# A change to a kernel

A Trainium2 kernel in Tile. Each change is traced through the code before it is run; then its result is given, and at the end why.

## The inputs

From the reference program:

~~~python
D_MODEL = 1024
BATCH = 1
SEQ = 256
DEPTH = 2
D_CONV = D_MODEL // 2
D_POOL = D_MODEL // 2
CONV_K = 31
POOL_WINDOWS = (2, 4, 8, 16)
N_POOL_GROUPS = len(POOL_WINDOWS)
POOL_GROUP = D_POOL // N_POOL_GROUPS
POOL_OUT_GROUP = D_MODEL // N_POOL_GROUPS
N_BRANCHES = 2
D_IN = 2 * D_CONV + D_POOL + N_BRANCHES * D_MODEL
N_EXPERT_GROUPS = 4
EXPERTS_PER_GROUP = 8
N_EXPERTS = N_EXPERT_GROUPS * EXPERTS_PER_GROUP
TOP_K = 2
D_EXPERT = D_MODEL // 4
N_MOD = 6
EPS = 1e-6
kernel_name = "hybrid_conformer_pool_hmoe_adaln"
_drawn_inputs = setup_inputs
def setup_inputs(seed: int = 0) -> dict:
    key = jax.random.key(seed)
    ks = jax.random.split(key, 24)
    f32 = jnp.float32
    nrm = lambda k, shape, scale: (jax.random.normal(k, shape, f32) * scale)
    return {
        "x": nrm(ks[0], (BATCH, SEQ, D_MODEL), 1.0),
        "c": nrm(ks[1], (BATCH, D_MODEL), 1.0),
        "mixer_norm_g": 1.0 + nrm(ks[2], (DEPTH, D_MODEL), 0.05),
        "w_ada": nrm(ks[3], (DEPTH, D_MODEL, N_MOD * D_MODEL), 0.5 * D_MODEL ** -0.5),
        "b_ada": nrm(ks[4], (DEPTH, N_MOD * D_MODEL), 0.02),
        "w_in": nrm(ks[5], (DEPTH, D_MODEL, D_IN), D_MODEL ** -0.5),
        "conv_w": nrm(ks[6], (DEPTH, CONV_K, D_CONV), CONV_K ** -0.5),
        "conv_b": nrm(ks[7], (DEPTH, D_CONV), 0.02),
        "conv_ln_g": 1.0 + nrm(ks[8], (DEPTH, D_CONV), 0.05),
        "conv_ln_b": nrm(ks[9], (DEPTH, D_CONV), 0.02),
        "w_conv_out": nrm(ks[10], (DEPTH, D_CONV, D_MODEL), D_CONV ** -0.5),
        "b_conv_out": nrm(ks[11], (DEPTH, D_MODEL), 0.02),
        "pool_w": nrm(ks[12], (DEPTH, N_POOL_GROUPS, POOL_GROUP, POOL_OUT_GROUP), POOL_GROUP ** -0.5),
        "pool_scale": 1.0 + nrm(ks[13], (DEPTH, D_MODEL), 0.1),
        "w_out": nrm(ks[14], (DEPTH, D_MODEL, D_MODEL), D_MODEL ** -0.5),
        "ffn_norm_g": 1.0 + nrm(ks[15], (DEPTH, D_MODEL), 0.05),
        "w_router_group": nrm(ks[16], (DEPTH, D_MODEL, N_EXPERT_GROUPS), D_MODEL ** -0.5),
        "b_router_group": nrm(ks[17], (DEPTH, N_EXPERT_GROUPS), 0.01),
        "w_router_expert": nrm(ks[18], (DEPTH, D_MODEL, N_EXPERTS), D_MODEL ** -0.5),
        "b_router_expert": nrm(ks[19], (DEPTH, N_EXPERTS), 0.01),
        "w_expert_gate": nrm(ks[20], (DEPTH, N_EXPERTS, D_MODEL, D_EXPERT), D_MODEL ** -0.5),
        "w_expert_up": nrm(ks[21], (DEPTH, N_EXPERTS, D_MODEL, D_EXPERT), D_MODEL ** -0.5),
        "w_expert_down": nrm(ks[22], (DEPTH, N_EXPERTS, D_EXPERT, D_MODEL), D_EXPERT ** -0.5),
        "final_norm_g": 1.0 + nrm(ks[23], (D_MODEL,), 0.05),
    }
def setup_inputs(seed=0):
    import zlib
    import numpy as np
    out = dict(_drawn_inputs(seed))
    spreads = {}
    factors = {'mixer_norm_g': 2.668,
     'conv_b': 5.169,
     'conv_ln_g': 3.905,
     'conv_ln_b': 7.336,
     'b_conv_out': 6.111,
     'b_router_group': 25.222,
     'b_router_expert': 19.291}
    for name, (base, spread) in spreads.items():
        noise = np.random.default_rng([zlib.crc32(name.encode()), seed]).standard_normal(out[name].shape)
        drawn = base * np.exp(spread * noise) if base else spread * noise
        out[name] = __import__('jax').numpy.asarray(drawn.astype(out[name].dtype))
    for name, factor in factors.items():
        out[name] = (out[name] * factor).astype(out[name].dtype)
    return out
~~~

## The kernel

This version passes the check below. Parts that the changes do not touch are left out, as marked.

~~~python
from contextlib import ExitStack
import concourse.bass as bass
import concourse.tile as tile
from concourse import mybir
from concourse._compat import with_exitstack
F32 = mybir.dt.float32
F32R = mybir.dt.float32r
BF = mybir.dt.bfloat16
I32 = mybir.dt.int32
U32 = mybir.dt.uint32
AF = mybir.ActivationFunctionType
OP = mybir.AluOpType
AX = mybir.AxisListType
E = mybir.EngineType
PSUM = bass.MemoryType.PSUM
P = 128
D = 1024
KC = D // P
SEQ = 256
TT = SEQ // P
DEPTH = 2
DCONV = 512
CONV_K = 31
WINDOWS = (2, 4, 8, 16)
NG = 4
EPG = 8
NE = NG * EPG
DE = 256
EPS = 1e-6
CAP = 64
SPC = 256
NCHUNK = SEQ * 2 // SPC
LAST = SEQ * 2 - CAP
RING = 14
SPARE = {"X0": ("mixers", 84), "wh": ("mixers", 84), "hT": ("mixers", 24), "bigA": ("routed", 84), "bigB": ("routed", 84)}
RC = 8 + NE
BIG = 3.0e38
LEAD = 2
START = {0: ((0, 0), 0, 1, 4, 2, 5, 3, 6, 7, (0, 1), (1, 0), (1, 1)),
         1: ((0, 0), (0, 1), 0, 1, 4, 2, 5, 3, 6, 7, (1, 0), (1, 1))}
DIV_DVE = {0, 1, 2, 3}
FILL = (12, 24)
TAPS1, TAPS2 = 7, 6
ON_DVE = {2, 4, 6, 8, 30, 32, 34, 35, 36, 38}
@with_exitstack
def trunk(ctx, tc, x, c, mixer_norm_g, w_ada, b_ada, w_in, conv_w, conv_b, conv_ln_g, conv_ln_b,
          w_conv_out, b_conv_out, pool_w, pool_scale, w_out, ffn_norm_g,
          w_router_group, b_router_group, w_router_expert, b_router_expert,
          w_expert_gate, w_expert_up, w_expert_down, final_norm_g, out):
    nc = tc.nc
    cst = ctx.enter_context(tc.tile_pool(name="cst", bufs=1))
    ring = ctx.enter_context(tc.tile_pool(name="ring", bufs=RING))
    work = ctx.enter_context(tc.tile_pool(name="work", bufs=1))
    two = ctx.enter_context(tc.tile_pool(name="two", bufs=2))
    psA = ctx.enter_context(tc.tile_pool(name="psA", bufs=2, space=PSUM))
    psB = ctx.enter_context(tc.tile_pool(name="psB", bufs=2, space=PSUM))
    psT = ctx.enter_context(tc.tile_pool(name="psT", bufs=1, space=PSUM))
    psD = ctx.enter_context(tc.tile_pool(name="psD", bufs=3, space=PSUM))
    def pa(shape):
        return psA.tile(shape, F32, name="pa", tag="pa")
    def pb(shape):
        return psB.tile(shape, F32, name="pb", tag="pb")
    def pt(shape):
        return psT.tile(shape, F32, name="pt", tag="pt")
    def pd(shape):
        return psD.tile(shape, F32, name="pd", tag="pd")
    stream = []
    tiles = {}
    small = []
    held = {}
    spare = {}
    finished = set()
    state = {"issued": 0, "mixers": -1, "routed": -1}
    def plan(key, src, shape, q=None):
        stream.append((key, src, shape, q))
    def trickle():
        if small:
            dst, src = small.pop(0)
            nc.sync.dma_start(out=dst, in_=src)
    def room(key, q):
        if sum(k not in finished for k in held) < RING:
            held[key] = 1
            return ring.tile([P, 2048], F32, name="wt", tag="wt")
        if q is not None:
            for tag, (when, last) in SPARE.items():
                if state[when] >= key[1] and q < last and spare.get(tag) in (None, *finished):
                    spare[tag] = key
                    return work.tile([P, 2048], F32, name="wx", tag=tag)
    def issue():
        while state["issued"] < len(stream):
            key, src, (a, b), q = stream[state["issued"]]
            t = room(key, q)
            if t is None:
                return
            v = t[:, :a * b].rearrange("p (a b) -> p a b", b=b)
            if isinstance(src, tuple):
                v = v.rearrange("p (i k) h -> p i k h", i=2)
                for i, sr in enumerate(src):
                    nc.sync.dma_start(out=v[:, i], in_=sr)
            else:
                nc.sync.dma_start(out=v, in_=src)
            tiles[key] = v
            state["issued"] += 1
            trickle()
    def need(*keys):
        return [tiles[k] for k in keys]
    def done(key):
        finished.add(key)
        issue()
    def plan_ada(l, m, part=range(4)):
        v = w_ada[l].rearrange("(p k) n -> p k n", k=KC)
        for i in part:
            plan(("ada", l, m, i), v[:, 2 * i:2 * i + 2, m * D:(m + 1) * D], (2, D))
    def plan_in(l, g):
        v = w_in[l].rearrange("(p k) n -> p k n", k=KC)
        for i in range(2):
            if g < 2:
                c = g * 512 + i * 256
                yield ("in", l, g, i), v[:, :, c:c + 256], (KC, 256)
            else:
                yield ("in", l, g, i), v[:, 4 * i:4 * i + 4, g * 512:(g + 1) * 512], (4, 512)
    def plan_out(l):
        for nm, w, n in (("co", w_conv_out, 2), ("wo", w_out, 4)):
            v = w[l].rearrange("(j p) n -> p j n", p=P)
            for i in range(n):
                plan((nm, l, i), v[:, 2 * i:2 * i + 2, :], (2, D))
# ... lines 127 to 145 left out
    late = {l: [(l, 3), (l, 4)] for l in range(DEPTH)}
    post = {0: [(0, 5), (1, 0), (1, 1)], 1: [(1, 5)]}
    for l in range(DEPTH):
        for a in pre[l]:
# ... lines 150 to 162 left out
        plan_out(l)
        for a in post[l]:
            plan_ada(*a)
        for e in range(0, NE, 2):
            plan_pair(l, e)
    cT = cst.tile([P, KC], F32, name="cT")
    nc.scalar.dma_start(out=cT, in_=c[0].rearrange("(p k) -> p k", k=KC))
    xs = cst.tile([P, TT, D], F32, name="xs")
    for tt in range(TT):
        nc.scalar.dma_start(out=xs[:, tt, :], in_=x[0, tt * P:(tt + 1) * P, :])
    idc = cst.tile([P, P + 4], F32, name="idc")
    ident = idc[:, 2:P + 2]
    ones = cst.tile([P, P], F32, name="ones")
    tri = cst.tile([P, P], BF, name="tri")
    onesb = cst.tile([P, P], BF, name="onesb")
    Q = cst.tile([P, 2, P], F32, name="Q")
    jmp = work.tile([P, P], I32, name="jmp", tag="xn")
# ... lines 180 to 187 left out
    io64 = cst.tile([P, NE], F32, name="io64")
    ioq = cst.tile([P, NE // 2, 2], F32, name="ioq")
    iob = cst.tile([P, NE // 2], F32, name="iob")
    iog = cst.tile([P, NG, EPG], F32, name="iog")
    io32 = cst.tile([P, NE], F32, name="io32")
    io256 = cst.tile([P, SPC], F32, name="io256")
# ... lines 194 to 200 left out
    mhalf = cst.tile([P, 2], F32, name="mhalf")
    nc.vector.memset(mhalf, -0.5)
    deps = cst.tile([P, 1], F32, name="deps")
    nc.vector.memset(deps, EPS)
    rc16 = cst.tile([P, 4, 16], F32, name="rc16")
    io16 = cst.tile([P, 16], F32, name="io16")
# ... lines 207 to 211 left out
    cact = cst.tile([P, KC], F32, name="cact")
    cb = cst.tile([P, KC, 32], F32, name="cb")
    nc.scalar.activation(cact, cT, AF.Silu)
    nc.vector.tensor_copy(cb, cact[:, :, None].to_broadcast([P, KC, 32]))
    L = [{} for _ in range(DEPTH)]
    def small_ada(l):
        s = L[l]
        s["bcol"] = cst.tile([P, 6, KC], F32, name=f"bcol{l}")
        small.append((s["bcol"], b_ada[l].rearrange("(m p k) -> p m k", p=P, k=KC)))
        for nm, v in (("mg", mixer_norm_g), ("fg", ffn_norm_g)):
            s[nm] = cst.tile([P, KC], F32, name=f"{nm}{l}")
            small.append((s[nm], v[l].rearrange("(p k) -> p k", k=KC)))
        for nm in ("A1", "B1", "A2", "B2"):
            s[nm] = cst.tile([P, KC], F32, name=f"{nm}{l}")
    def small_mix(l):
        s = L[l]
        rt = work.tile([P, 2 * P + D], F32, name="rows", tag="hT")
# ... lines 229 to 239 left out
        s["wr"] = wr = work.tile([P, KC, RC], F32, name="wr")
# ... lines 241 to 243 left out
        s["br"] = work.tile([P, RC], F32, name="br")
# ... lines 245 to 248 left out
    def vec_cols(l):
        s = L[l]
        p = pt([P, 2, P])
        for i in range(2):
            nc.tensor.transpose(p[:, i, :], s["rows"][:, i, :], ident)
        col = work.tile([P, 152], F32, name="cols")
        nc.vector.tensor_copy(col[:, :124], p[:, 0, :124])
        nc.vector.tensor_copy(col[:, 124:], p[:, 1, :28])
        s["cw"] = col[:, :124].rearrange("p (k j) -> p k j", j=4)
        s["cb"], s["lg"], s["lb"] = (col[:, i:i + 4] for i in (124, 128, 132))
        s["bo"], s["ps"] = (col[:, i:i + 8] for i in (136, 144))
    def halves(v, h):
        return v.rearrange("p (m k) -> p m k", k=KC)[:, :, 4 * h:4 * h + 4]
    pending = []
    def flush(keep=None):
        held = []
        while pending:
            m, f = pending.pop(0)
            if m == keep:
                held.append((m, f))
            else:
                f()
        pending.extend(held)
    def ada_gen(l, m):
        s = L[l]
        row = m in (2, 5)
        ps = pd([P, 512])
        for i in range(4):
            w, = need(("ada", l, m, i))
            for a in range(2):
                for h in range(2):
                    j = 64 * h + 32 * a
                    nc.tensor.matmul(ps[j:j + 32, :], cb[:, 2 * i + a, :], halves(w[:, a, :], h),
                                     start=i == 0, stop=i == 3)
                    yield
            done(("ada", l, m, i))
        part = two.tile([P, 512], F32, name="part", bufs=3)
        nc.scalar.copy(part, ps)
        def bias(eng):
            pv = part.rearrange("p (m k) -> p m k", k=4)
            for h in range(2):
                r = slice(64 * h, 64 * h + 1)
                eng.tensor_tensor(pv[r], pv[r], halves(s["brow"][r], h), op=OP.add)
        if m == 2:
            bias(nc.gpsimd)
        def fin():
            if row:
                if m == 5:
                    bias(nc.vector)
                s["g1" if m == 2 else "g2"] = g = work.tile([P, D], F32, name="gb")
                for h in range(2):
                    p = pd([P, 512])
                    nc.tensor.matmul(p, Q[:, h, :], part, start=True, stop=True)
                    nc.scalar.copy(halves(g, h), p)
                return
            p = (pt if m in (0, 3) else pd)([P, 4, P])
            pk = part.rearrange("p (m k) -> p k m", k=4)
            for k in range(4):
                nc.tensor.transpose(p[:, k, :], pk[:, k, :], ident)
            nm = {0: "B1", 1: "A1", 3: "B2", 4: "A2"}[m]
            nc.vector.tensor_reduce(out=s[nm].rearrange("p (h k) -> p k h", h=2),
                                    in_=p[:, :, ::32].rearrange("p k (h a) -> p k h a", h=2), axis=AX.X, op=OP.add)
            nc.vector.tensor_tensor(s[nm], s[nm], s["bcol"][:, m, :], op=OP.add)
            if nm[0] == "A":
                nc.vector.scalar_tensor_tensor(s[nm], s[nm], 1.0, s["mg" if nm == "A1" else "fg"],
                                               op0=OP.add, op1=OP.mult)
        pending.append((m, fin))
    def square(tt, h, dst, ss):
        hs = slice(h * 512, (h + 1) * 512)
        nc.scalar.activation(dst[:, hs], xs[:, tt, hs], AF.Square, scale=float(D) ** -0.5, accum_out=ss[:, h:h + 1])
    def rms_scale(tt, ss):
        sm = two.tile([P, 1], F32, name="sm")
        nc.vector.scalar_tensor_tensor(sm, ss[:, 0:1], ss[:, 1:2], deps, op0=OP.add, op1=OP.add)
        rs = two.tile([P, 1], F32, name="rs", bufs=4)
        nc.gpsimd.tensor_tensor(rs, sm, mhalf[:, :1], op=OP.pow)
        return rs
    def mm3(o, ah, al, bh, bl, start, stop):
        nc.tensor.matmul(o, ah, bh, start=start, stop=False, skip_group_check=True)
        nc.tensor.matmul(o, ah, bl, start=False, stop=False, skip_group_check=True)
        nc.tensor.matmul(o, al, bh, start=False, stop=stop, skip_group_check=True)
    def mixer(l, mix, norm, g1):
        s = L[l]
        xn, rss = norm
        hT = [work.tile([P, KC, SEQ], F32R, name="hhl", tag=t) for t in ("bigA", "bigB")]
# ... lines 333 to 335 left out
        def transpose_x():
            hps.extend((pa, pb)[kp % 2]([P, 2, SEQ]) for kp in range(4))
            for tt in range(TT):
                v = xn[:, tt, :].rearrange("p (m k) -> p k m", k=KC)
                for k in range(KC):
                    nc.tensor.transpose(hps[k // 2][:, k % 2, tt * P:(tt + 1) * P], v[:, k, :], ident)
        def modulate(kp):
            if kp % 2 == 0:
                st["ft"] = (mix, work)[kp // 2].tile([P, 4, SEQ], F32, name="hf", tag=("acc", "t1")[kp // 2])
            f = st["f", kp] = st["ft"][:, 2 * (kp % 2):2 * (kp % 2) + 2, :]
            for kk in range(2):
                k = 2 * kp + kk
                if kp == 1:
                    nc.scalar.activation(f[:, kk, :], hps[kp][:, kk, :], AF.Identity, bias=s["B1"][:, k:k + 1],
                                         scale=s["A1"][:, k:k + 1])
                else:
                    nc.vector.tensor_scalar(f[:, kk, :], hps[kp][:, kk, :], s["A1"][:, k:k + 1], s["B1"][:, k:k + 1],
                                            op0=OP.mult, op1=OP.add)
        def divide(kp):
            f = st["f", kp]
            ks = slice(2 * kp, 2 * kp + 2)
            nc.scalar.copy(hT[0][:, ks, :], f)
            eng = nc.vector if kp in DIV_DVE else nc.gpsimd
            eng.tensor_tensor(hT[1][:, ks, :], f, hT[0][:, ks, :].bitcast(F32), op=OP.subtract)
        vpad = work.tile([P, 4, 30 + SEQ], F32, name="vpad")
        upad = work.tile([P, 4, 16 + SEQ], F32, name="upad", tag="gb")
# ... lines 362 to 365 left out
        bufs = [tuple(work.tile([P, 2, 1024], F32R, name=nm, tag=tag) for nm, tag in pair)
                for pair in ((("whi0", "wh"), ("wlo0", "wl0")), (("whi1", "xn"), ("wlo1", "wl1")))]
        sp = {}
        def do_split(n, hf):
            if n >= len(seq):
                return
            w = tiles[seq[n]]
            b = w.shape[2] // 2
            if n == 19 and hf == 0:
                bufs.append(tuple(work.tile([P, 2, 1024], F32R, name=nm, tag=tag)
# ... lines 376 to 384 left out
        def mms(n, hf, between=None):
# ... lines 386 to 390 left out
            else:
                if n % 2 == 0 and hf == 0:
                    st["ps"] = [(pa, pb)[bp]([P, 2, SEQ]) for bp in range(2)]
                cols, ks = 2, range(4 * (n % 2), 4 * (n % 2) + 4)
            for c in range(cols):
                o = st["ps"][0][:, hf, :] if n < 4 else st["ps"][hf][:, c, :]
                bank = hf if n < 4 else c
                for k in ks:
                    kk = k - ks[0]
                    cs = slice(c * P, (c + 1) * P)
                    mm3(o, hi[:, kk, cs], lo[:, kk, cs], hT[0][:, k, :], hT[1][:, k, :],
                        k == 0 and bank == 0, k == KC - 1)
                if between and c == 0:
                    between()
        def evac(n):
# ... lines 406 to 423 left out
        def conv(q):
            c = 0 if q < 4 else min(TAPS1 * (q - 4), 26) if q < 8 else 26 + TAPS2 * (q - 8)
            d = 0 if q < 4 else min(TAPS1 * (q - 3), 26) if q < 8 else 26 + TAPS2 * (q - 7)
            for t, j in taps[c:26 if q == 7 else d]:
                src = vpad[:, j, t:t + SEQ]
                w = s["cw"][:, t, j:j + 1]
                if t == 0 and j % 2 == 0:
                    cacc.append(pd([P, 2, SEQ]))
                a = cacc[j // 2][:, j % 2, :]
# ... lines 433 to 438 left out
        def pw_of(i):
            return st["pw"][:, 3:7] if i % 2 else st["pw"][:, 0:4]
        def pool_sum(i):
            if i == 0:
                st["pw"] = work.tile([P, 7, n16], F32, name="pw", tag="hT")
            prev = pw_of(i - 1) if i else upad
            d = 1 << i
            lo = (1, 3, 7, 16)[i]
            nc.gpsimd.tensor_tensor(pw_of(i)[:, i:, lo:], prev[:, i:, lo:], prev[:, i:, lo - d:n16 - d], op=OP.add)
        def pool_mean(i):
            if i == 0:
                st["pooled"] = work.tile([P, 4, SEQ], F32, name="pooled", tag="t1")
            nc.scalar.activation(st["pooled"][:, i, 16:], pw_of(i)[:, i, 32:], AF.Copy, scale=1.0 / WINDOWS[i])
        def pool_diff():
            v = st["pooled"]
            for i in range(4):
                nc.gpsimd.tensor_tensor(v[:, i, :16], pw_of(i)[:, i, 16:32], rc16[:, i, :], op=OP.mult)
            nc.gpsimd.tensor_tensor(v, v, upad[:, :, 16:], op=OP.subtract)
        def pool_out(m2):
            pw = tiles["pw", l]
            p = (pt if m2 % 2 else pd)([P, 2, SEQ])
            for q in range(2):
                nc.tensor.matmul(p[:, q, :], pw[:, m2, q * P:(q + 1) * P], st["pooled"][:, m2, :],
                                 start=True, stop=True)
            for q in range(2):
                m = 2 * m2 + q
                nc.vector.scalar_tensor_tensor(st["mixed"][:, m, :], p[:, q, :], s["ps"][:, m:m + 1],
                                               st["mixed"][:, m, :], op0=OP.mult, op1=OP.mult)
        def total(src):
            t = two.tile([P, 2, SEQ], F32, name="lt", tag="part", bufs=3)
            nc.vector.tensor_tensor(t, src[:, :2, :], src[:, 2:, :], op=OP.add)
            nc.vector.tensor_tensor(t[:, 0, :], t[:, 0, :], t[:, 1, :], op=OP.add)
            return t[:, 0, :]
        def ln_a():
            t = total(acc)
            pm = pd([P, SEQ])
            nc.tensor.matmul(pm, ones, t, start=True, stop=True)
            nc.vector.scalar_tensor_tensor(acc, pm[:, None, :].to_broadcast([P, 4, SEQ]), -1.0 / DCONV, acc,
                                           op0=OP.mult, op1=OP.add)
            sq = work.tile([P, 4, SEQ], F32, name="sq", tag="vpad")
            nc.scalar.activation(sq, acc, AF.Square)
            st["sq"] = total(sq)
        def ln_b():
# ... lines 482 to 485 left out
            ve = two.tile([P, TT], F32, name="ve")
            nc.vector.tensor_scalar(ve, pv, 1.0 / DCONV, EPS, op0=OP.mult, op1=OP.add)
            rs = two.tile([P, TT], F32, name="rs2")
            nc.gpsimd.tensor_tensor(rs, ve, mhalf, op=OP.pow)
            rb = work.tile([P, TT, P], F32, name="rb", tag="vpad")
# ... lines 491 to 493 left out
        def ln_c():
# ... lines 495 to 498 left out
            ah = work.tile([P, 4, SEQ], F32R, name="ah", tag="vpad")
            al = work.tile([P, 4, SEQ], F32R, name="al", tag="t1")
# ... lines 501 to 507 left out
        with tc.manual_schedule(engines={E.PE, E.DVE, E.Activation, E.Pool}):
# ... lines 509 to 516 left out
            sg = work.tile([P, 4, SEQ], F32, name="sg", tag="t1")
            acc = mix.tile([P, 4, SEQ], F32, name="acc")
            for n in range(14):
                if n == 6:
                    st["mixed"] = work.tile([P, 8, SEQ], F32, name="mixed", tag="X0")
                if n == 11:
                    st["ga"] = work.tile([P, 8, SEQ], F32, name="ga", tag="hT")
                for hf in range(2):
                    mms(n, hf, ln_b if (n, hf) == (13, 1) else None)
                    if n == 0 and hf == 1:
                        vec_cols(l)
                    if n == 13:
# ... lines 529 to 536 left out
                    conv(2 * n + hf)
                    if hf == 0 and 7 <= n <= 10:
                        pool_mean(n - 7)
                    do_split(n + 2, hf)
                    if hf == 0 and 6 <= n <= 9:
                        pool_sum(n - 6)
                    if (n, hf) == (10, 1):
# ... lines 544 to 547 left out
                if n % 2:
                    flush(2 if n < 11 else None)
                if n == 0:
                    for _ in g1:
                        pass
                if n == 7 and l + 1 < DEPTH:
                    small_ada(l + 1)
            for _ in lates:
                pass
            mhl = [work.tile([P, 8, SEQ], F32R, name="mhl", tag=t) for t in ("bigA", "bigB")]
            ah, al = st["ah"], st["al"]
            cps = [(pa if q % 2 == 0 else pb)([P, 2, SEQ]) for q in range(4)]
            mt4 = mix.tile([P, 4, SEQ], F32, name="mt4", tag="acc")
            def mixed_a(m2):
                for q in (2 * m2, 2 * m2 + 1):
                    t = mt4[:, q % 4, :]
                    nc.vector.scalar_tensor_tensor(t, cps[q // 2][:, q % 2, :], s["bo"][:, q:q + 1], st["ga"][:, q, :],
                                                   op0=OP.add, op1=OP.mult)
                    nc.gpsimd.tensor_tensor(t, st["mixed"][:, q, :], t, op=OP.add)
            def mixed_b(m2):
                for q in (2 * m2, 2 * m2 + 1):
                    t = mt4[:, q % 4, :]
                    nc.scalar.copy(mhl[0][:, q, :], t)
                    nc.vector.tensor_tensor(mhl[1][:, q, :], t, mhl[0][:, q, :].bitcast(F32), op=OP.subtract)
            for i in range(2):
                for m in range(8):
                    hi, lo = sp[14 + i, m // 4]
                    ms = slice(m % 4 * P, (m % 4 + 1) * P)
                    for jj in range(2):
                        j = 2 * i + jj
                        mm3(cps[m // 2][:, m % 2, :], hi[:, jj, ms], lo[:, jj, ms], ah[:, j, :], al[:, j, :],
                            j == 0 and m % 2 == 0, j == 3)
                    if i == 1 and m % 2:
                        mixed_a(m // 2)
                        if m > 1:
# ... lines 583 to 585 left out
                if i == 0:
                    flush()
            ps = [[pd([P, 512]), pd([P, 512])], [pd([P, 512]), pt([P, 512])]]
            def out_mm(i, tt, hs=range(2)):
                ts = slice(tt * P, (tt + 1) * P)
                for h in hs:
                    hi, lo = sp[16 + i, h]
                    for mm in range(2):
                        m = 2 * i + mm
                        mm3(ps[tt][h], mhl[0][:, m, ts], mhl[1][:, m, ts], hi[:, mm, :], lo[:, mm, :], m == 0, m == 7)
            def out_add(tt, hs=range(2)):
                for h in hs:
                    hs = slice(h * 512, (h + 1) * 512)
                    t = two.tile([P, 512], F32, name="ot", tag="part", bufs=3)
                    nc.vector.tensor_tensor(t, ps[tt][h], s["g1"][:, hs], op=OP.mult)
                    nc.vector.tensor_tensor(xs[:, tt, hs], xs[:, tt, hs], t, op=OP.add)
# ... lines 602 to 610 left out
            router_prep(l)
        return out_mm, out_add
    def router_prep(l):
        s = L[l]
        b2 = work.tile([P, KC, RC], F32, name="b2", tag="t1")
        nc.vector.tensor_tensor(b2, s["wr"], s["B2"][:, :, None].to_broadcast([P, KC, RC]), op=OP.mult)
        b2s = two.tile([P, RC], F32, name="b2s", bufs=1)
        nc.vector.tensor_reduce(out=b2s, in_=b2.rearrange("p k e -> p e k"), axis=AX.X, op=OP.add)
        p = pd([P, RC])
        nc.tensor.matmul(p, ones, b2s, start=True, stop=True)
        s["lb2"] = work.tile([P, RC], F32, name="lb2")
        nc.vector.tensor_tensor(s["lb2"], p, s["br"], op=OP.add)
        nc.vector.tensor_tensor(s["wr"], s["wr"], s["A2"][:, :, None].to_broadcast([P, KC, RC]), op=OP.mult)
    def route(l, moe, out_mm, out_add):
        s = L[l]
        xT = work.tile([P, KC, SEQ], F32, name="xT", tag="wl1")
        xhl = [work.tile([P, TT, D], F32R, name="xhl", tag=t) for t in ("bigA", "bigB")]
        scr = work.tile([P, TT, D], F32, name="scr", tag="xn")
        rtile = work.tile([P, 4 * (30 + SEQ)], F32, name="rtile", tag="vpad")
        rtop = [0]
        def rt(name, shape, dt=F32):
            n = 1
            for d in shape[1:]:
                n *= d
            w = n // 2 if dt == BF else n
            v = rtile[:, rtop[0]:rtop[0] + w]
            rtop[0] += w
            if dt != F32:
                v = v.bitcast(dt)
            return v.rearrange(*{2: ("p a -> p a",), 3: ("p (a b) -> p a b",), 4: ("p (a b c) -> p a b c",)}[len(shape)],
                               **dict(zip("abc"[:len(shape) - 2], shape[1:-1])))
        lg = rt("lg", [P, TT, RC])
        gm = rt("gm", [P, TT, 8])
        gx = rt("gx", [P, TT, 8], U32)
        gi = rt("gi", [P, TT])
        pen = rt("pen", [P, TT, NE])
        lm = rt("lm", [P, TT, NE])
        em = rt("em", [P, TT, 8])
        ex = rt("ex", [P, TT, 8], U32)
        ei = rt("ei", [P, TT, 2])
        O = rt("O", [P, TT, 2, NE])
        O12 = rt("O12", [P, TT, NE], BF)
        L12 = rt("L12", [P, TT, NE], BF)
        ov = rt("ov", [P, TT, NE])
        px = rt("px", [P, TT, NE])
        po = rt("po", [P, TT, 2, NE])
        pk = rt("pk", [P, TT, 2])
        code = rt("code", [P, 2, TT, 2])
        so = rt("so", [P, NE])
        si = rt("si", [P, NE], I32)
        G2 = work.tile([P, 2, TT, SPC], F32R, name="G2", tag="t1")
        rss = []
        gens = [ada_gen(*a) for a in post[l]]
        def fill(n):
            while n and gens:
                if next(gens[0], 0) == 0:
                    gens.pop(0)
                else:
                    n -= 1
        sss = [two.tile([P, 2], F32, name="ss") for _ in range(TT)]
        tps, rps = {}, {}
        def trans(tt):
            v = xs[:, tt, :].rearrange("p (m k) -> p k m", k=KC)
            tps[tt] = [pa([P, 4, P]), pb([P, 4, P])]
            for h in range(2):
                for kk in range(4):
                    nc.tensor.transpose(tps[tt][h][:, kk, :], v[:, 4 * h + kk, :], ident)
        def evac(tt):
            ts = slice(tt * P, (tt + 1) * P)
            nc.scalar.copy(xT[:, :4, ts], tps[tt][0])
            nc.vector.tensor_copy(xT[:, 4:, ts], tps[tt][1])
        def split(tt, h):
            hs = slice(4 * h, 4 * h + 4)
            x = xs[:, tt, :].rearrange("p (m k) -> p k m", k=KC)[:, hs]
            hi, lo = (t[:, tt, :].rearrange("p (k m) -> p k m", k=KC)[:, hs] for t in xhl)
            return x, hi, lo
        def xn_hi(tt, h):
            x, hi, _ = split(tt, h)
            if tt and h:
                nc.vector.tensor_scalar(hi, x, rss[tt], None, op0=OP.mult)
            else:
                nc.scalar.activation(hi, x, AF.Identity, scale=rss[tt])
        def xn_lo(tt, h):
            x, hi, lo = split(tt, h)
            nc.vector.scalar_tensor_tensor(lo, x, rss[tt], hi.bitcast(F32), op0=OP.mult, op1=OP.subtract)
        def router(tt):
            p = rps[tt] = pa([P, RC])
            for k in range(KC):
                nc.tensor.matmul(p, xT[:, k, tt * P:(tt + 1) * P], s["wr"][:, k, :], start=k == 0, stop=k == KC - 1)
        def topk_a(tt):
            p = rps[tt]
            nc.vector.scalar_tensor_tensor(lg[:, tt, :], p, rss[tt], s["lb2"], op0=OP.mult, op1=OP.add)
            nc.vector.max(out=gm[:, tt, :], in_=lg[:, tt, :EPG])
            nc.vector.max_index(out=gx[:, tt, :], in_max=gm[:, tt, :], in_values=lg[:, tt, :EPG])
            nc.vector.tensor_copy(gi[:, tt:tt + 1], gx[:, tt, 0:1])
            nc.vector.tensor_scalar(pen[:, tt, :], iog.rearrange("p g e -> p (g e)"), gi[:, tt:tt + 1], -BIG,
                                    op0=OP.not_equal, op1=OP.mult)
        def topk_b(tt):
            nc.vector.tensor_tensor(lm[:, tt, :], lg[:, tt, EPG:], pen[:, tt, :], op=OP.add)
            nc.vector.max(out=em[:, tt, :], in_=lm[:, tt, :])
            nc.vector.max_index(out=ex[:, tt, :], in_max=em[:, tt, :], in_values=lm[:, tt, :])
            nc.vector.tensor_copy(ei[:, tt, :], ex[:, tt, 0:2])
            nc.vector.tensor_tensor(O[:, tt], io32[:, None, :].to_broadcast([P, 2, NE]),
                                    ei[:, tt, :, None].to_broadcast([P, 2, NE]), op=OP.is_equal)
            nc.vector.tensor_tensor(O12[:, tt, :], O[:, tt, 0], O[:, tt, 1], op=OP.add)
            nc.vector.tensor_scalar(pen[:, tt, :], io32, ei[:, tt, 0:1], None, op0=OP.is_gt)
            nc.vector.scalar_tensor_tensor(L12[:, tt, :], io32, ei[:, tt, 1:2], pen[:, tt, :], op0=OP.is_gt, op1=OP.add)
        def count():
            p = r["rp"] = pb([P, 4, NE])
            mm = []
            for tt in range(TT):
                mm += [(tt, onesb, L12[:, t2, :]) for t2 in range(TT)]
                mm += [(tt, onesb, O12[:, t2, :]) for t2 in range(tt)]
                mm.append((tt, tri, O12[:, tt, :]))
            mm += [(2, onesb, L12[:, t2, :]) for t2 in range(TT)]
            mm += [(3, onesb, O12[:, t2, :]) for t2 in range(TT)]
            for i, (q, a, b) in enumerate(mm):
                nc.tensor.matmul(p[:, q, :], a, b, start=i == 0, stop=i == len(mm) - 1, skip_group_check=True)
        def pick(dst, src):
            nc.vector.tensor_tensor(po, O, src[:, :, None, :].to_broadcast([P, TT, 2, NE]), op=OP.mult)
            nc.vector.tensor_reduce(out=dst, in_=po, axis=AX.X, op=OP.add)
        def place():
            pick(pk, r["rp"][:, :TT, :])
            for ch in range(NCHUNK):
                if ch:
                    nc.vector.tensor_scalar(pk, pk, float(-SPC), None, op0=OP.add)
                for tt in range(TT):
                    onehot(G2[:, ch], tt, pk[:, tt, :])
        def windows():
            nc.vector.tensor_scalar(so, r["rp"][:, 2, :], float(LAST), None, op0=OP.min)
            nc.vector.tensor_copy(si, so)
            cm = rt("cm", [P, 1])
            nc.vector.tensor_reduce(out=cm, in_=r["rp"][:, 3, :], axis=AX.X, op=OP.max)
            r["fl"] = rt("fl", [P, 1], I32)
            nc.vector.tensor_scalar(r["fl"], cm, float(CAP), None, op0=OP.is_gt)
        def codes():
            lim = pen[:, 0, :]
            nc.vector.tensor_scalar(lim, r["rp"][:, 2, :], float(CAP), None, op0=OP.add)
            nc.vector.tensor_tensor(ov, r["rp"][:, :TT, :], lim[:, None, :].to_broadcast([P, TT, NE]), op=OP.is_ge)
            nc.vector.scalar_tensor_tensor(px, ov, 4096.0, r["rp"][:, :TT, :], op0=OP.mult, op1=OP.add)
            nc.vector.tensor_tensor(px, px, so[:, None, :].to_broadcast([P, TT, NE]), op=OP.subtract)
            for i, t in enumerate((io64, ioq.rearrange("p a b -> p (a b)"))):
                cd = pen
                nc.vector.tensor_tensor(cd, px, t[:, None, :].to_broadcast([P, TT, NE]), op=OP.add)
                pick(code[:, i], cd)
        XTp = [work.tile([P, KC // 2, NCHUNK * SPC], F32, name="XTp", tag=f"wl{h}") for h in range(2)]
        def gather(h):
            for z in range(4):
                kp, ch = 2 * h + z % 2, z // 2
                p = ((pa, pa, pd, pb), (pd, pd, pa, pa))[h][z]([P, 2, SPC])
                for kk in range(2):
                    k = 2 * kp + kk
                    for tt in range(TT):
                        for q in range(2):
                            nc.tensor.matmul(p[:, kk, :], xhl[q][:, tt, k * P:(k + 1) * P], G2[:, ch, tt, :],
                                             start=kk + tt + q == 0, stop=tt + q == 2, skip_group_check=True)
                for kk in range(2):
                    k = 2 * kp + kk
                    dst = XTp[h][:, k % 4, ch * SPC:(ch + 1) * SPC]
                    if kp % 2:
                        nc.scalar.activation(dst, p[:, kk, :], AF.Identity, bias=s["B2"][:, k:k + 1],
                                             scale=s["A2"][:, k:k + 1])
                    else:
                        nc.vector.tensor_scalar(dst, p[:, kk, :], s["A2"][:, k:k + 1], s["B2"][:, k:k + 1],
                                                op0=OP.mult, op1=OP.add)
        r = dict(XTp=XTp, rss=rss, lg=lg, lm=lm, gm=gm, em=em, O=O, ov=ov, po=po, code=code, si=si, rt=rt, fill=fill)
        out_mm(2, 0)
        out_mm(3, 0)
        out_add(0)
        out_mm(2, 1)
        for h in range(2):
            square(0, h, scr[:, 0, :], sss[0])
        trans(0)
        rss.append(rms_scale(0, sss[0]))
        evac(0)
        xn_hi(0, 0)
        xn_hi(0, 1)
        out_mm(3, 1, [0])
        out_add(1, [0])
        router(0)
        topk_a(0)
        square(1, 0, scr[:, 1, :], sss[1])
        out_mm(3, 1, [1])
        state["mixers"] = l
        issue()
        s["brow"] = work.tile([P, D], F32, name="brow", tag="ra")
        for z in (0, 64):
            nc.gpsimd.dma_start(out=s["brow"][z:z + 1, :], in_=b_ada[l:l + 1, 5 * D:6 * D])
        out_add(1, [1])
        xn_lo(0, 0)
        square(1, 1, scr[:, 1, :], sss[1])
        rss.append(rms_scale(1, sss[1]))
        xn_lo(0, 1)
        fill(6)
        trans(1)
        evac(1)
        xn_hi(1, 0)
        xn_hi(1, 1)
        topk_b(0)
        fill(3)
        router(1)
        topk_a(1)
        topk_b(1)
        xn_lo(1, 0)
        fill(FILL[0])
        count()
        place()
        fill(FILL[1])
        xn_lo(1, 1)
        windows()
        gather(0)
        gather(1)
        state["routed"] = l
        issue()
        codes()
        return r
        return r
    def onehot(G, tt, sl):
        nc.vector.tensor_scalar(G[:, tt, :], io256, sl[:, 0:1], None, op0=OP.is_equal)
        nc.vector.scalar_tensor_tensor(G[:, tt, :], io256, sl[:, 1:2], G[:, tt, :].bitcast(F32),
                                       op0=OP.is_equal, op1=OP.add)
    def softmax(l, r):
        rt, O, lg, gm, lm, em = (r[k] for k in ("rt", "O", "lg", "gm", "lm", "em"))
        ge = rt("ge", [P, TT, NG])
        nc.vector.tensor_tensor(ge, lg[:, :, :NG], gm[:, :, 0:1].to_broadcast([P, TT, NG]), op=OP.subtract)
        em2 = rt("em2", [P, TT, NE])
        nc.vector.tensor_tensor(em2, lm, em[:, :, 0:1].to_broadcast([P, TT, NE]), op=OP.subtract)
        pe = rt("pe", [P, TT, 2])
        nc.vector.tensor_tensor(pe, em[:, :, 0:2], em[:, :, 0:1].to_broadcast([P, TT, 2]), op=OP.subtract)
        for t in (ge, em2, pe):
            nc.scalar.activation(t, t, AF.Exp)
        dm = rt("dm", [P, 1])
        nc.scalar.activation(dm, pe[:, 0, 0:1], AF.Silu)
        r.update(ge=ge, em2=em2, pe=pe)
    def weights(l, r, at=None):
        rt, O, ge, em2, pe = (r[k] for k in ("rt", "O", "ge", "em2", "pe"))
        if at is not None:
            top = [0]
            def rt(name, shape):
                n = 1
                for d in shape[1:]:
                    n *= d
                v = at[:, top[0]:top[0] + n]
                top[0] += n
                return v.rearrange("p (a b) -> p a b", b=shape[2]) if len(shape) == 3 else v.rearrange(
                    "p (a b c) -> p a b c", b=shape[2], c=shape[3])
        pg = rt("pg", [P, TT, 1])
        nc.vector.tensor_reduce(out=pg, in_=ge, axis=AX.X, op=OP.add)
        nc.vector.reciprocal(pg, pg)
        es = rt("es", [P, TT, 1])
        nc.vector.tensor_reduce(out=es, in_=em2, axis=AX.X, op=OP.add)
        nc.vector.reciprocal(es, es)
        pn = rt("pn", [P, TT, 2])
        nc.vector.tensor_tensor(pn, pe, es.to_broadcast([P, TT, 2]), op=OP.mult)
        dn = rt("dn", [P, TT, 1])
        nc.vector.tensor_tensor(dn, pn[:, :, 0:1], pn[:, :, 1:2], op=OP.add)
        nc.vector.reciprocal(dn, dn)
        nc.vector.tensor_tensor(pn, pn, pg.to_broadcast([P, TT, 2]), op=OP.mult)
        wt = rt("wt", [P, TT, 2])
        nc.vector.tensor_tensor(wt, pn, dn.to_broadcast([P, TT, 2]), op=OP.mult)
        cw = r["po"]
        nc.vector.tensor_tensor(cw, O, wt[:, :, :, None].to_broadcast([P, TT, 2, NE]), op=OP.mult)
        r["cw"] = cw
        if at is None:
            r["wb"] = wb = rt("wb", [P, TT, 2, NE // 2])
            nc.vector.tensor_tensor(wb, cw[:, :, :, ::2], cw[:, :, :, 1::2], op=OP.add)
    def spread(r):
        code = r["code"]
        rq = two.tile([P, TT, 2, P], F32, name="rq", tag="part", bufs=3)
        dg = two.tile([P, TT, 2, P], F32, name="dg", tag="part", bufs=3)
# ... lines 881 to 893 left out
        r["ur"] = work.tile([P, 2, TT, P], F32, name="ur")
        nc.scalar.copy(r["ur"], pu.rearrange("p t i c -> p i t c"))
    def overflow(l, r, moe):
        s = L[l]
        eng = [E.PE, E.Activation, E.DVE, E.Pool]
        flag = nc.values_load(r["fl"][0:1, 0:1], engines=eng, min_val=0, max_val=1)
        with tc.If(flag > 0):
            xo = work.tile([P, 2, D], F32, name="xo", tag="xn")
            xn = xo[:, 0].rearrange("p (k m) -> p k m", k=KC)
            hT = xo[:, 1].rearrange("p (k t) -> p k t", k=KC)
            wsp = r["XTW"][1].rearrange("p a c -> p (a c)")
            weights(l, r, two.tile([P, 512], F32, name="wsc", tag="part", bufs=3))
            wov = r["lm"]
            nc.vector.tensor_tensor(wov, r["cw"][:, :, 0], r["cw"][:, :, 1], op=OP.add)
            nc.vector.tensor_tensor(wov, r["ov"], wov, op=OP.mult)
            for tt in range(TT):
                nc.scalar.activation(xn, xs[:, tt, :].rearrange("p (m k) -> p k m", k=KC), AF.Identity,
                                     scale=r["rss"][tt])
                for h in range(2):
                    p = pa([P, 4, P])
                    for kk in range(4):
                        nc.tensor.transpose(p[:, kk, :], xn[:, 4 * h + kk, :], ident)
                    for kk in range(4):
                        k = 4 * h + kk
                        nc.vector.tensor_scalar(hT[:, k, :], p[:, kk, :], s["A2"][:, k:k + 1], s["B2"][:, k:k + 1],
                                                op0=OP.mult, op1=OP.add)
                for e in range(NE):
                    p = pa([P, 2, DE])
                    for i, wsrc in enumerate((w_expert_gate, w_expert_up)):
                        wv = wsrc[l, e].rearrange("(p k) h -> p k h", k=KC)
                        for h in range(2):
                            w = wsp.rearrange("p (k h) -> p k h", h=DE)
                            nc.gpsimd.dma_start(out=w, in_=wv[:, 4 * h:4 * h + 4, :])
                            for kk in range(4):
                                k = 4 * h + kk
                                nc.tensor.matmul(p[:, i, :], hT[:, k, :], w[:, kk, :], start=k == 0, stop=k == KC - 1)
                    sl = moe.tile([P, DE], F32, name="sl")
                    nc.scalar.activation(sl, p[:, 0, :], AF.Silu)
                    ac = sl
                    nc.vector.scalar_tensor_tensor(ac, sl, wov[:, tt, e:e + 1], p[:, 1, :], op0=OP.mult, op1=OP.mult)
                    q = pt([P, 2, P])
                    for h in range(2):
                        nc.tensor.transpose(q[:, h, :], ac[:, h * P:(h + 1) * P], ident)
                    aT = moe.tile([P, 2, P], F32, name="aT")
                    nc.vector.tensor_copy(aT, q)
                    o = [pd([P, 512]) for _ in range(2)]
                    for h in range(2):
                        nc.gpsimd.dma_start(out=wsp, in_=w_expert_down[l, e].rearrange("(j p) n -> p j n", p=P)[:, h])
                        for n in range(2):
                            nc.tensor.matmul(o[n], aT[:, h, :], wsp[:, n * 512:(n + 1) * 512], start=h == 0, stop=h == 1)
                    for n in range(2):
                        ns = slice(n * 512, (n + 1) * 512)
                        t = two.tile([P, 512], F32, name="ot", tag="part", bufs=3)
                        nc.vector.tensor_tensor(t, o[n], s["g2"][:, ns], op=OP.mult)
                        nc.vector.tensor_tensor(xs[:, tt, ns], xs[:, tt, ns], t, op=OP.add)
    def experts(l, r, moe):
# ... lines 950 to 952 left out
        XTW = r["XTW"] = [work.tile([P, KC, 2 * CAP], F32, name="XTW", tag=t) for t in ("t1", "ra")]
        regs = {}
        def window(b, hs=range(2)):
            if b >= nb:
                return
            for h in hs:
                for j in range(2):
                    e = 2 * b + j
                    if h == hs[0]:
                        regs[e] = nc.values_load(r["si"][0:1, e:e + 1], engines=[E.Activation], min_val=0, max_val=LAST)
                    nc.scalar.copy(XTW[b % 2][:, 4 * h:4 * h + 4, CAP * j:CAP * j + CAP],
                                   r["XTp"][h][:, :, bass.ds(regs[e], CAP)])
        def prep(b):
            if b >= nb:
                return
            g = GTs[b] = moe.tile([P, TT, P], F32R, name="GT", bufs=2)
            u = r["ur"]
            nc.vector.tensor_scalar(g, u[:, 0], iob[:, b:b + 1], None, op0=OP.is_equal)
            nc.vector.scalar_tensor_tensor(g, u[:, 1], iob[:, b:b + 1], g.bitcast(F32), op0=OP.is_equal, op1=OP.add)
        def scatter(b, part):
            if b < 0:
                return
            h, tt = divmod(part, 2)
            hs = slice(h * 512, (h + 1) * 512)
            o = outs[part] = (pa if part < 2 else pd)([P, 512])
            nc.tensor.matmul(o, GTs[b][:, tt, :], ys[b][0][:, hs], start=True, stop=False)
            nc.tensor.matmul(o, GTs[b][:, tt, :], ys[b][1][:, hs], start=False, stop=True)
        def add(b, part):
            if b < 0:
                return
            h, tt = divmod(part, 2)
            hs = slice(h * 512, (h + 1) * 512)
            nc.vector.tensor_tensor(xs[:, tt, hs], xs[:, tt, hs], outs.pop(part), op=OP.add)
# ... lines 986 to 998 left out
        def gain(b, n):
            y = downs["y", n] = two.tile([P, 512], F32, name="y", tag="part", bufs=3)
            nc.vector.tensor_tensor(y, downs.pop(n), s["g2"][:, n * 512:(n + 1) * 512], op=OP.mult)
            nc.scalar.copy(ys[b][0][:, n * 512:(n + 1) * 512], y)
        def rest(b, n):
            yh, yl = (v[:, n * 512:(n + 1) * 512] for v in ys[b])
            nc.vector.tensor_tensor(yl, downs.pop(("y", n)), yh.bitcast(F32), op=OP.subtract)
        outs, downs = {}, {}
        aTs = {}
        def blocks():
          with tc.manual_schedule(engines={E.PE, E.DVE, E.Activation}):
            for b in range(nb):
                p = pb([P, 2, DE])
                XT = XTW[b % 2]
# ... lines 1013 to 1024 left out
                sl = moe.tile([P, DE], F32, name="sl", bufs=1)
# ... lines 1026 to 1033 left out
                aTs[b] = moe.tile([P, 2, P], F32, name="aT", bufs=1)
                nc.vector.tensor_copy(aTs[b], q)
                scatter(b - 1, 3)
                window(b + 1)
                for part in range(1, 4):
                    add(b - 1, part)
                yhl = work.tile([P, 2, D], F32R, name="yhl", tag="xn")
                ys[b] = (yhl[:, 0, :], yhl[:, 1, :])
                if b == nb - 1:
                    break
                for n in range(2):
                    down(b, n)
                gain(b, 0)
                prep(b + 1)
                rest(b, 0)
                gain(b, 1)
                rest(b, 1)
                for j in range(2):
                    done(("ed", l, 2 * b + j))
                if b == 5 and l + 1 < DEPTH:
                    small_mix(l + 1)
                if l + 1 == DEPTH and b in (5, 9):
                    final_gain(b)
          with tc.manual_schedule(engines={E.PE, E.DVE, E.Activation, E.Pool}):
            b = nb - 1
            xn = work.tile([P, TT, D], F32, name="xn", tag="X0")
            sss = [two.tile([P, 2], F32, name="ss") for _ in range(TT)]
            rss = []
            for n in range(2):
                down(b, n)
                done(("ed", l, 2 * b + n))
            gain(b, 0)
            rest(b, 0)
            gain(b, 1)
            scatter(b, 0)
            scatter(b, 1)
            add(b, 0)
            rest(b, 1)
            add(b, 1)
            for tt in range(TT):
                square(tt, 0, xn[:, tt, :], sss[tt])
            for tt in range(TT):
                scatter(b, 2 + tt)
                add(b, 2 + tt)
            for tt in range(TT):
                if l + 1 == DEPTH:
                    nc.gpsimd.tensor_tensor(xn[:, tt, :512], xs[:, tt, :512], fin_g["b"][:, :512], op=OP.mult)
                square(tt, 1, xn[:, tt, :], sss[tt])
            for tt in range(TT):
                rss.append(rms_scale(tt, sss[tt]))
            if l + 1 == DEPTH:
                finish(xn, rss)
          return xn, rss
        window(0)
        softmax(l, r)
        r["fill"](100)
        flush()
        overflow(l, r, moe)
        weights(l, r)
        return blocks
    fin_g = {}
    def final_gain(b):
        if b == 5:
            fz = work.tile([P, 2, D], F32, name="fz", tag="hT")
            fin_g["row"], fin_g["b"] = fz[:, 0, :], fz[:, 1, :]
            nc.gpsimd.memset(fin_g["row"], 0.0)
            nc.scalar.dma_start(out=fin_g["row"][0:1, :], in_=final_norm_g.rearrange("(a n) -> a n", a=1))
        else:
            for h in range(2):
                p = pd([P, 512])
                nc.tensor.matmul(p, Q[:, 0, :], fin_g["row"][:, h * 512:(h + 1) * 512], start=True, stop=True)
                nc.scalar.copy(fin_g["b"][:, h * 512:(h + 1) * 512], p)
    def finish(xn, rss):
        h0, h1 = slice(0, 512), slice(512, 1024)
        for tt in range(TT):
            nc.scalar.activation(xn[:, tt, h0], xn[:, tt, h0], AF.Identity, scale=rss[tt])
            nc.vector.scalar_tensor_tensor(xn[:, tt, h1], xs[:, tt, h1], rss[tt], fin_g["b"][:, h1],
                                           op0=OP.mult, op1=OP.mult)
            for hs in (h0, h1):
                nc.sync.dma_start(out=out[0, tt * P:(tt + 1) * P, hs], in_=xn[:, tt, hs])
    small_ada(0)
    small_mix(0)
    issue()
    xn = work.tile([P, TT, D], F32, name="xn", tag="X0")
    rss = []
    for tt in range(TT):
        ss = two.tile([P, 2], F32, name="ss")
        for h in range(2):
            square(tt, h, xn[:, tt, :], ss)
        rss.append(rms_scale(tt, ss))
    norm = xn, rss
    for l in range(DEPTH):
        for a in pre[l]:
            for _ in ada_gen(*a):
                pass
            flush()
        g1 = ada_gen(l, 2)
        for _ in range(4 * lead[l]):
            next(g1)
        with tc.tile_pool(name=f"mix{l}", bufs=1) as mix:
            outs = mixer(l, mix, norm, g1)
        with tc.tile_pool(name=f"moe{l}", bufs=1) as moe:
            with tc.manual_schedule(engines={E.PE, E.DVE, E.Activation, E.Pool}):
                r = route(l, moe, *outs)
                blocks = experts(l, r, moe)
            norm = blocks()
_INS = ['x', 'c', 'mixer_norm_g', 'w_ada', 'b_ada', 'w_in', 'conv_w', 'conv_b', 'conv_ln_g', 'conv_ln_b',
        'w_conv_out', 'b_conv_out', 'pool_w', 'pool_scale', 'w_out', 'ffn_norm_g',
        'w_router_group', 'b_router_group', 'w_router_expert', 'b_router_expert',
        'w_expert_gate', 'w_expert_up', 'w_expert_down', 'final_norm_g']
_OUTS = [((1, SEQ, D), 'float32')]
def kernel(**inputs):
# ... lines 1146 to 1150 left out
    for name in _INS:
        a = _np.ascontiguousarray(inputs[name])
        arrays[f"in_{name}_dram"] = a
        args.append(nc.dram_tensor(f"in_{name}_dram", a.shape, mybir.dt.from_np(a.dtype), kind="ExternalInput").ap())
    for i, (shape, dtype) in enumerate(_OUTS):
        dt = mybir.dt.from_np(_np.dtype(dtype))
        args.append(nc.dram_tensor(f"out_{i}_dram", shape, dt, kind="ExternalOutput").ap())
# ... lines 1158 to 1162 left out
~~~

## The check

Each version is built for the chip and then run in the instruction-level simulator with its race detector on. The run must end, and the outputs must be finite and agree with the reference within bounds. A version can fail by a data race, a semaphore race, a deadlock, NaN or inf, wrong values, a read of memory that it has not written, or a refusal by the build. The simulator fills memory that was never written with NaN and refuses most reads of bytes that still belong to an earlier tile. Tile gives a tile its slot at its first write; tiles of one tag take their slots in the order in which the code first writes them, while other ready work may be reordered; a deadlock over slots is found when the kernel is built.

## Change 1, to the kernel above

~~~diff
--- before.py
+++ after.py
@@ -819,6 +819,7 @@
         xn_lo(1, 1)
         windows()
         gather(0)
+        flush()
         gather(1)
         state["routed"] = l
         issue()
@@ -1086,9 +1087,9 @@
           return xn, rss
         window(0)
         softmax(l, r)
+        overflow(l, r, moe)
         r["fill"](100)
         flush()
-        overflow(l, r, moe)
         weights(l, r)
         return blocks
     fin_g = {}
~~~

### Trace

1. The diff, hunk by hunk.
- Hunk 1: adds `flush()` in `route` between `gather(0)` and `gather(1)`. Touches `pending`, the `fin` closures of `ada_gen`, PSUM tags `pd` and `pt`, work tag `gb`, two-pool tag `part`.
- Hunk 2: moves `overflow(l, r, moe)` in `experts` from after `r["fill"](100); flush()` to before it. Touches the read of `s["g2"]`, tags `part`, `pa`, `pd`, `pt`, `xn`, and the `tc.If` block.

2. Is `s["g2"]` defined when `overflow` is traced? It is set in `fin` of `ada_gen(l, 5)`, appended to `pending` only when the generator runs past its last `yield`. Each generator has 4×2×2 = 16 yields; the 17th `next` runs `part`, the copy and `pending.append`, returns 0 and costs no count. Before the new `flush`, `route` fills 6 + 3 + 12 + 24 = 45.
- Layer 0, `post[0] = [(0,5),(1,0),(1,1)]`: 16 for (0,5), 16 for (1,0), 13 for (1,1). Fins of (0,5) and (1,0) are pending; (1,1) has issued i = 0..2 and one matmul of i = 3.
- Layer 1, `post[1] = [(1,5)]`: done after 16, fin pending.
The new `flush()` therefore defines `g2` in both layers before `overflow` names it.

3. What does the early flush read? `bias(nc.vector)` reads `s["brow"]` rows 0 and 64, written by the two gpsimd DMAs earlier in `route`. `g = work.tile(..., name="gb")` replaces `g1`, whose last reader is `out_add(1, [1])`, already traced. Fin (1,0) reads `L[1]["bcol"]`, set up by `small_ada(l + 1)` at n == 7, with its DMA trickled by the many issues since, and writes `L[1]["B1"]`, while `gather` reads `L[0]["B2"]`. It uses `pt`, whose previous tile `ps[1][1]` was last read in `out_add`. Each operand has an earlier writer.

4. `pd` slots (bufs=3) around the new flush, layer 0. The `ps` tile of (1,1) has been written and stays live until `nc.scalar.copy(part, ps)`, traced only in `fill(100)`. That pins one slot. `gather(0)` takes one `pd` (z=2), read at once by DVE. Fin (0,5) takes two in turn, each released by `nc.scalar.copy(halves(g, h), p)`. `gather(1)` takes two more, each released by its own evacuation. Two free slots rotate and every release precedes the next need, so no cycle arises here.

5. `pd` slots inside the moved `overflow`, layer 0. Before the change, `fill(100)` and `flush()` finished (1,1) first, leaving all three slots free. Now `ps` of (1,1) still holds one slot across the whole `If`, since its last three matmuls and the copy come after it. Inside, `o = [pd([P, 512]) for _ in range(2)]` needs two live at once: for h=0 both `o[0]` and `o[1]` are written, for h=1 both accumulate, then `tensor_tensor(t, o[n], s["g2"]...)` frees them. Count: 1 + 2 = 3 = bufs. For e = 0, e = 1, a middle e and e = 31 the pair waits only on reads traced before it. It fits exactly.

6. `part` slots (bufs=3) inside `overflow`. The `part` tiles of (0,5) and (1,0) are consumed by the new flush; that of (1,1) is first written after the `If`. Inside, `wsc` is written and read by `weights`, last through `wt` into `cw`, then the `ot` tiles rotate. `spread` makes `rq` and `dg` in this tag; its reads are partly left out, as are the first lines of `experts`. Without hunk 1 two slots would be pinned, but with it none from `ada_gen` is.

7. Does the open accumulation of (1,1) survive the block? The Trainium skill, page PSUM — Partial Sum Buffer, states that a `first_mm` matmul clears written-bits only in the bank holding its output. `ps` is a live tile in its own bank; the `start=True` matmuls and transposes inside the `If` land in other tiles, hence other banks. The three remaining `start=False` matmuls add onto quadrants whose bits i = 0 set. The ring tile ("ada",1,1,3) stays live until `done`, and the block uses no ring tile.

8. Neighbours after the move. `weights(l, r)` still follows `overflow` and rewrites `po`; `softmax` still precedes both, so `ge`, `em2`, `pe` are written. Fin (1,1) takes one `pd` and writes `A1` of layer 1 before `mixer(1)`. `done(("ada",1,1,3))` comes later in trace order; `plan_pair` and the `need` calls of `blocks` are left out, and the call still precedes `blocks`. Layer 1 has no open generator at the `If`, so `fill(100)` and `flush()` are empty there.

9. Weighing. No missing name, unwritten read or slot cycle follows from the printed lines. The riskiest new state is the `pd` tile of (1,1) held live across `tc.If` with its accumulation open; `psD` at `bufs=3` against the two tiles of `o = [pd([P, 512]) for _ in range(2)]` closes it with no margin, and a slot deadlock at build is the fault to expect if the unseen lines pin another `pd`. The forecast is a pass.

Verdict before the run: it passes the check (chance of passing: 77 in 100).

### Result

The version deadlocked.

~~~text
DeadlockException: Deadlock detected!
Tile vpad_6634 (needed by I-6636, InstMemset from kernel.py::362) is waiting for a slot of tag 'vpad' (without tag= or offset=, a tile's tag is its name) of pool 'work' (bufs=1); all of that tag's slots are held by rtile_1681.
Tile upad_6635 (needed by I-6637, InstMemset from kernel.py::363) is waiting for a slot of tag 'gb' of pool 'work' (bufs=1); all of that tag's slots are held by gb_2001.
Tile pd_2182 (needed by I-2119, BassTileConditionalBlock from kernel.py::901) is waiting for a slot of tag 'pd' (without tag= or offset=, a tile's tag is its name) of pool 'psD' (bufs=3); only 1 of that tag's slots is held (by pd_1927), but this control-flow block can't start until as many are free as its body uses.
Tile wt_4966 (needed by I-4967, InstDMACopy from kernel.py::99) is waiting for a slot of tag 'wt' (without tag= or offset=, a tile's tag is its name) of pool 'ring' (bufs=14); all of that tag's slots are held by wt_1587, wt_1805, wt_1833, wt_1863, wt_1870, wt_1880, wt_1910, wt_1916, wt_1922, wt_1932, wt_1939, wt_1946, wt_4927, wt_4963.
Tile wx_5060 (needed by I-5061, InstDMACopy from kernel.py::101) is waiting for a slot of tag 'hT' of pool 'work' (bufs=1); all of that tag's slots are held by wx_1785.
Tile wx_5266 (needed by I-5267, InstDMACopy from kernel.py::101) is waiting for a slot of tag 'bigA' of pool 'work' (bufs=1); all of that tag's slots are held by wx_2059.
Tile wx_5268 (needed by I-5269, InstDMACopy from kernel.py::99) is waiting for a slot of tag 'bigB' of pool 'work' (bufs=1); all of that tag's slots are held by wx_2061.
Tile wx_5297 (needed by I-5298, InstDMACopy from kernel.py::101) is waiting for a slot of tag 'X0' of pool 'work' (bufs=1); all of that tag's slots are held by wx_4977.
Tile wx_5369 (needed by I-5370, InstDMACopy from kernel.py::101) is waiting for a slot of tag 'wh' of pool 'work' (bufs=1); all of that tag's slots are held by wx_4980.
[cut]
~~~

## Why change 1 failed

Another version passed the same check. Against the failing version:

~~~diff
--- before.py
+++ after.py
@@ -39,7 +39,7 @@
 START = {0: ((0, 0), 0, 1, 4, 2, 5, 3, 6, 7, (0, 1), (1, 0), (1, 1)),
          1: ((0, 0), (0, 1), 0, 1, 4, 2, 5, 3, 6, 7, (1, 0), (1, 1))}
 DIV_DVE = {0, 1, 2, 3}
-FILL = (12, 24)
+FILL = 12
 TAPS1, TAPS2 = 7, 6
 ON_DVE = {2, 4, 6, 8, 30, 32, 34, 35, 36, 38}
 @with_exitstack
@@ -661,8 +661,8 @@
         G2 = work.tile([P, 2, TT, SPC], F32R, name="G2", tag="t1")
         rss = []
         gens = [ada_gen(*a) for a in post[l]]
-        def fill(n):
-            while n and gens:
+        def fill(n, keep=0):
+            while n and len(gens) > keep:
                 if next(gens[0], 0) == 0:
                     gens.pop(0)
                 else:
@@ -812,10 +812,10 @@
         topk_a(1)
         topk_b(1)
         xn_lo(1, 0)
-        fill(FILL[0])
+        fill(FILL)
         count()
         place()
-        fill(FILL[1])
+        fill(100, max(0, len(post[l]) - 2))
         xn_lo(1, 1)
         windows()
         gather(0)
~~~

The deciding entry is `pd_2182`, needed by the conditional block I-2119, the `tc.If(flag > 0)` of `overflow`. The rule comes from the message: the block cannot start until as many `pd` slots are free as its body uses.

In layer 0 `route` fills 6 + 3 + 12 + 24 = 45 steps: 16 + 16 + 13. So `ps = pd([P, 512])` of `ada_gen(1, 1)` is written and holds a slot, likely `pd_1927`. Its release, `nc.scalar.copy(part, ps)`, is traced in `r["fill"](100)`, now after the block. The body makes 2 × 32 × 2 = 128 `pd` tiles. Two free slots did not suffice, so it claims all three. The block waits for `ps`, and the release of `ps` waits for the block. The other entries likely follow from this one.

The original was protected by `fill(100)` and `flush()` standing before `overflow`. The repair's `fill(100, max(0, len(post[l]) - 2))` with `len(gens) > keep` finishes (1,0) in layer 0, (0,5) having ended within the 6 + 3 + 12 = 21 steps before it, and leaves (1,1) unstarted; it takes the place of the fill of 24. This cures the cycle.

On a chip. The build stops while the instructions are being ordered, so no program exists and nothing reaches a chip.

The trace in hindsight. Step 5 found the right tile and closed it wrongly: "Count: 1 + 2 = 3 = bufs ... It fits exactly." It assumed that tiles inside `tc.If` take slots one at a time, as in straight-line code, so it counted the peak of two live tiles. The printed code showed a conditional block whose body rotates 128 `pd` tiles through `psD` at `bufs=3`, entered with one slot pinned by a tile whose release is traced after the block. It also showed that the original order emptied `gens` and `pending` before entry. A zero-margin count resting on an unchecked allocation rule should have stayed open.

Step 9 repeated the closure and expected a deadlock only "if the unseen lines pin another `pd`"; the message shows one held slot was enough. The counts of step 2 hold. Step 7 concerns a schedule that was never built.

To carry over. When a change moves a `tc.If` block earlier, list for each tag its body uses the tiles written before the block and released only after it. Where the body rotates through a tag, count its demand as all of the tag's slots, not the peak number live.
